# A change to a kernel

A Trainium2 kernel in raw Bass. Each change is traced through the code before it is run; then its result is given, and at the end why.

## The inputs

From the reference program:

~~~python
D_MODEL = 1024
BATCH = 1
SEQ = 512
DEPTH = 1
NORM_EPS = 1e-6
N_MOD = 6
RW_HEADS = 8
RW_HEAD_DIM = 64
RW_WIDTH = RW_HEADS * RW_HEAD_DIM
RW_DECAY_LORA = 64
RW_AAA_LORA = 64
RW_GATE_LORA = 128
RW_GN_EPS = 64e-5
RW_COLS = 3 * RW_WIDTH + RW_DECAY_LORA + RW_AAA_LORA + RW_GATE_LORA
NSA_HEADS = 8
NSA_KV_GROUPS = 2
NSA_HPG = NSA_HEADS // NSA_KV_GROUPS
NSA_HEAD_DIM = 64
NSA_WIDTH = NSA_HEADS * NSA_HEAD_DIM
NSA_KV_WIDTH = NSA_KV_GROUPS * NSA_HEAD_DIM
NSA_N_BRANCH = 3
NSA_COLS = NSA_WIDTH + 6 * NSA_KV_WIDTH + NSA_N_BRANCH * NSA_HEADS
CMP_LEN = 32
CMP_STRIDE = 16
CMP_RATIO = CMP_LEN // CMP_STRIDE
CMP_HIDDEN = 256
SEL_BLK = 64
SEL_RATIO = SEL_BLK // CMP_STRIDE
SEL_TOPN = 16
WINDOW = 512
Q_BLK = 128
ROPE_THETA = 10000.0
MASK_NEG = -1e30
SEL_FORCE = 1e9
N_BRANCHES = 2
MERGE_COLS = N_BRANCHES * D_MODEL
IN_COLS = RW_COLS + NSA_COLS + MERGE_COLS
N_EXPERT_GROUPS = 4
EXPERTS_PER_GROUP = 8
N_EXPERTS = N_EXPERT_GROUPS * EXPERTS_PER_GROUP
~~~

The reference program's inputs, by name, type and shape:

~~~text
x: float32 [1, 512, 1024]
c: float32 [1, 1024]
w_ada: float32 [1, 1024, 6144]
b_ada: float32 [1, 6144]
norm_mix_g: float32 [1, 1024]
w_in: float32 [1, 1024, 5144]
rwkv_mu: float32 [1, 1792]
rwkv_w0: float32 [1, 512]
rwkv_w2: float32 [1, 64, 512]
rwkv_a0: float32 [1, 512]
rwkv_a2: float32 [1, 64, 512]
rwkv_g2: float32 [1, 128, 512]
rwkv_kk: float32 [1, 512]
rwkv_ka: float32 [1, 512]
rwkv_rk: float32 [1, 8, 64]
rwkv_ln_w: float32 [1, 512]
rwkv_ln_b: float32 [1, 512]
cmp_pe_k: float32 [1, 32, 64]
cmp_w1_k: float32 [1, 2048, 256]
cmp_w2_k: float32 [1, 256, 64]
cmp_pe_v: float32 [1, 32, 64]
cmp_w1_v: float32 [1, 2048, 256]
cmp_w2_v: float32 [1, 256, 64]
p_rwkv: float32 [1, 512, 1024]
p_nsa: float32 [1, 512, 1024]
w_out: float32 [1, 1024, 1024]
norm_ffn_g: float32 [1, 1024]
w_router_grp: float32 [1, 1024, 4]
b_router_grp: float32 [1, 4]
w_router_exp: float32 [1, 1024, 32]
b_router_exp: float32 [1, 32]
moe_w_gate: float32 [1, 32, 1024, 512]
moe_w_up: float32 [1, 32, 1024, 512]
moe_w_down: float32 [1, 32, 512, 1024]
norm_final_g: float32 [1024]
~~~

## The kernel

This version passes the check below. Parts that the changes do not touch are left out, as marked.

~~~python
from contextlib import ExitStack
import numpy as np
import concourse.bass as bass
from concourse import mybir
P = 128
D = 1024
T = 512
NT = T // P
KD = D // P
RW = 512
HEADS = 8
HD = 64
# ... lines 13 to 21 left out
NG = 4
# ... lines 23 to 38 left out
def constants():
# ... lines 40 to 48 left out
        same = (i[:, None] % HD // (2 * m)) == (half_of[None, :] // (2 * m))
        parts[f"lvl{n}"] = same & (i[:, None] % (2 * m) < m) & (half_of[None, :] % (2 * m) >= m)
    parts["lvlid"] = i[:, None] % HD == half_of[None, :]
# ... lines 52 to 77 left out
    at, cols, n, common = {}, [], 0, 0
    for k in sorted(parts, key=late):
        at[k] = (n, n + parts[k].shape[1])
# ... lines 81 to 120 left out
def build(nc, A, out):
    consts_np, at, NC = constants()
    units = stream_units(A)
    index = {name: n for n, (name, _) in enumerate(units)}
# ... lines 125 to 127 left out
    for n, (_, parts) in enumerate(units):
# ... lines 129 to 134 left out
    with ExitStack() as top:
        stage_sems = []
        def sem(name):
            stage_sems.append(nc.alloc_semaphore(name))
            return stage_sems[-1]
# ... lines 140 to 148 left out
        more = []
# ... lines 150 to 153 left out
        ps = top.enter_context(nc.psum_tensor("ps", [P, 8, 512], F32))
# ... lines 155 to 162 left out
        s_const = sem("s_const")
# ... lines 164 to 189 left out
        def norm_mod(ctx, tag, src, u, uT, g_row, junk, shift, scale, keep_rows):
            s_sq, s_sc, s_rt, s_u, s_uT, s_ev, s_row = (sem(f"{tag}_{x}") for x in
# ... lines 192 to 229 left out
            def evacuate(eng, i):
                for b in range(2):
                    eng.wait_ge(s_uT, 2 * i + b + 1)
                    eng.activation(uT[:, 4 * b:4 * b + 4, P * i:P * i + P],
                                   ps[:, (2 * i + b) % 4, :].rearrange("p (k t) -> p k t", k=4),
                                   ACT.Copy).then_inc(s_ev, 1)
# ... lines 236 to 303 left out
        s_c, s_h, s_small = sem("s_c"), sem("s_h"), sem("s_small")
        s_csig, s_dve, s_bf, s_par, s_parT = sem("s_csig"), sem("s_dve"), sem("s_bf"), sem("s_par"), sem("s_parT")
        s_acc, s_modp, s_mod, s_zp, s_ze, s_zbz, s_shift = (sem(f"s_{x}") for x in
            "acc modp mod zp ze zbz shift".split())
        c_ld, c_pe, c_kc, c_blk, c_g1, c_th, c_h, c_kT, c_dve, c_v0 = (
            sem(f"c_{n}") for n in "ld pe kc blk g1 th h kT dve v0".split())
        s_gd = [sem(f"s_gd{n}") for n in range(2)]
        (w_ld, w_th, w_kk, w_sq, w_ss, w_lp, w_e, w_rk, w_use, w_b, w_A, w_rn, w_pool, w_job,
         w_jobA, w_jobD) = (
            sem(f"w_{n}") for n in "ld th kk sq ss lp e rk use b A rn pool job jobA jobD".split())
# ... lines 314 to 323 left out
        last_of = {u: n for n, (_, u, _, _) in enumerate(ztiles) if u}
# ... lines 325 to 335 left out
        job_at = {(kind, c): k for k, (_, kind, c) in enumerate(jobs)}
        by_act = [sum(kind in "HVWAU" for _, kind, _ in jobs[:k + 1]) for k in range(len(jobs))]
        by_dve = [sum(kind in "SBPKC" for _, kind, _ in jobs[:k + 1]) for k in range(len(jobs))]
        def jobs_after(n, kinds):
            return [(k, kind, c) for k, (at_, kind, c) in enumerate(jobs) if at_ == n and kind in kinds]
        def side(k):
            return ps[:, 6 + k % 2, :]
        scan_at, outs_at, exp_at = ({a: c for c, a in enumerate(t)} for t in
                                    ((18, 20, 22, 28), (19, 21, 23, 29), (18, 20, 22, 28)))
        with nc.Block() as block:
# ... lines 346 to 364 left out
            def _(pool):
# ... lines 366 to 381 left out
                for n, name in enumerate(("k", "v")):
# ... lines 383 to 404 left out
                for i in range(NT):
                    pool.wait_ge(s_ze, 21 + i)
                    for b in range(2):
# ... lines 408 to 411 left out
                        cos = C("cos")[:, 32 * i:32 * i + 32].unsqueeze(1).to_broadcast([P, 4, 32])
                        sin = C("sin")[:, 32 * i:32 * i + 32].unsqueeze(1).to_broadcast([P, 4, 32])
# ... lines 414 to 420 left out
                for n in range(2):
                    for half in range(2):
                        for g in range(2):
                            src = kc2[:, n, g, :].rearrange("p (m r x) -> p r m x", r=8, x=2)
                            link(pool.tensor_tensor(blk[n][:, 8 * half:8 * half + 8, g, :],
                                                    src[:, :, half:half + NCMP, 0],
                                                    peT[:, n, 8 * half:8 * half + 8].unsqueeze(2)
                                                    .to_broadcast([P, 8, NCMP]), ALU.add))
# ... lines 429 to 431 left out
            def _(act):
# ... lines 433 to 439 left out
                for u in range(4):
                    act.wait_ge(s_modp, u + 1)
                    act.activation(mod[:, u // 2, 512 * (u % 2):512 * (u % 2) + 512], ps[:, 4 + u % 2, :],
                                   ACT.Copy).then_inc(s_mod, 1)
                act.wait_ge(s_parT, 1)
                act.activation(par[:, :], ps[:, 6, 0:34], ACT.Copy).then_inc(s_mod, 1)
# ... lines 446 to 448 left out
                for n, (kind, _, i, _) in enumerate(ztiles):
# ... lines 450 to 471 left out
                    act.activation(dst, src, ACT.Sigmoid if kind == "zg" else ACT.Copy).then_inc(s_ze, 1)
# ... lines 473 to 492 left out
                    for k, kind, c in jobs_after(n, "HVWA"):
# ... lines 494 to 496 left out
                        elif kind == "V":
                            act.activation(vt[:, :, P * c:P * c + P], side(k).rearrange("p (i d) -> p i d", i=NT),
                                           ACT.Copy).then_inc(w_jobA, 1)
# ... lines 500 to 519 left out
                    for u in ada_later[n]:
                        act.wait_ge(s_modp, u + 1)
                        act.activation(mod[:, u // 2, 512 * (u % 2):512 * (u % 2) + 512], ps[:, 4 + u % 2, :],
                                       ACT.Copy).then_inc(s_mod, 1)
# ... lines 524 to 527 left out
            def _(dve):
# ... lines 529 to 556 left out
                def scan_and_key(c):
# ... lines 558 to 565 left out
                    link(dve.tensor_tensor(lp[:, :, 1:], cum, mid.to_broadcast([P, NT, P]), ALU.subtract))
# ... lines 567 to 569 left out
                    t0, t1 = zd[:, 0:T], tmp[:, c % 2, :]
# ... lines 571 to 574 left out
                    dve.scalar_tensor_tensor(t1, rT[:, c, :], par[:, 30 + c:31 + c], kT_[:, c, :], ALU.mult, ALU.mult)\
# ... lines 576 to 587 left out
                def compressed_hidden(k, c):
# ... lines 589 to 601 left out
                    else:
# ... lines 603 to 605 left out
                        for t in range(2):
                            dve.tensor_copy(hidv[:, t, :, :, 0:NCMP], h3v[:, t, :, :].unsqueeze(2)
                                            .to_broadcast([P, 2, 4, NCMP])).then_inc(c_h, 1)
# ... lines 609 to 617 left out
                for n in range(len(ztiles) + 1):
# ... lines 619 to 656 left out
                    if zg0 + 4 <= n < zg0 + 4 + NT:
# ... lines 658 to 663 left out
                        cos = C("cos")[:, 32 * m:32 * m + 32].unsqueeze(1).to_broadcast([P, 16, 32])
                        sin = C("sin")[:, 32 * m:32 * m + 32].unsqueeze(1).to_broadcast([P, 16, 32])
# ... lines 666 to 670 left out
            def _(pe):
                pe.wait_ge(s_const, 16)
                pe.wait_ge(s_c, 32)
                def spread_mod(u):
# ... lines 675 to 682 left out
                    pe.matmul(ps[:, 4 + u % 2, :], C("ident")[0:12, u:u + 1].to_broadcast([12, P]), bada[:, :],
# ... lines 684 to 744 left out
                for n, (kind, name, i, c0) in enumerate(ztiles):
# ... lines 746 to 799 left out
        (a_bf, a_qT, a_q, a_kT, a_k, a_sc, a_dve, a_cad, a_csub, a_cex, a_cp, a_cT, a_cTe, a_S, a_mx, a_ex, a_rc, a_scl, a_TR,
         a_evD, a_evA, a_PV, a_o, a_oe) = (
            sem(f"a_{n}") for n in ("bf qT q kT k sc dve cad csub cex cp cT cTe S mx ex rc scl TR "
                                    "evD evA PV o oe").split())
# ... lines 804 to 809 left out
        with nc.Block() as block:
# ... lines 811 to 825 left out
            def _(dve):
# ... lines 827 to 829 left out
                for g in range(2):
                    gt = gate[:, :, :].rearrange("p i (h b) -> p i h b", b=3)[:, :, 4 * g:4 * g + 4, 0]
                    link(dve.tensor_tensor(gseen[:, g, :, :], gt, C("cseen").unsqueeze(2).to_broadcast([P, NT, CT]), ALU.mult))
# ... lines 833 to 839 left out
                def compressed(step):
                    for g in range(2):
                        if step == 0:
                            dve.wait_ge(a_sc, 1)
                            mask = C("cmask").rearrange("p (i n) -> p i n", i=NT).unsqueeze(2).to_broadcast([P, NT, CT, 32])
# ... lines 845 to 849 left out
                        elif step == 2:
                            dve.tensor_tensor(rows(g), rows(g), cmx[:, g, :].unsqueeze(2).to_broadcast([P, NT * CT, 32]),
# ... lines 852 to 858 left out
                        elif step == 4:
                            dve.tensor_tensor(rows(g), rows(g), csum[:, g, :].unsqueeze(2).to_broadcast([P, NT * CT, 32]),
# ... lines 861 to 880 left out
            def _(act):
                for i in range(NT):
                    act.wait_ge(a_qT, i + 1)
                    act.activation(qT[:, :, P * i:P * i + P], ps[:, i, :].rearrange("p (j t) -> p j t", j=CT),
                                   ACT.Copy, scale=HD ** -0.5).then_inc(a_q, 1)
                for t in range(NI + LAG + 2):
# ... lines 887 to 900 left out
                    if 0 <= e < NI and e % 2 == 1:
# ... lines 902 to 904 left out
                        act.activation(probT[e % 2][:, :, 0:rows_of(e)], ps[:, 4:6, 0:rows_of(e)], ACT.Copy).then_inc(a_evA, 1)
                    if t == 7:
                        act.wait_ge(a_cT, 1)
                        act.activation(pcT[:, :, :], ps[:, 4:6, :], ACT.Copy).then_inc(a_cTe, 1)
                    o = (t - LAG - 1) // GI - 1
                    if o >= 0 and (t - LAG - 1) % GI == 0:
                        act.wait_ge(a_o, o + 1)
                        act.activation(ynT[:, o, :], ps[:, 6 + o % 2, :], ACT.Copy).then_inc(a_oe, 1)
# ... lines 913 to 982 left out
                        evicted(t - LAG - 1)
                        for g in range(2):
                            for i in range(NT):
                                ins = pe.transpose(ps[:, 4 + g, P * i:P * i + P], pcs[:, g, P * i:P * i + P], ident)
                        ins.then_inc(a_cT, 1)
                        pe.wait_ge(a_cTe, 1)
                    if 0 <= t - LAG < NI:
                        turned(t - LAG)
                    if 0 <= t - LAG - 1:
                        weighted(t - LAG - 1)
        stage2.close()
        attn.close()
        end_stage()
        stage3 = top.enter_context(ExitStack())
        def L8(name):
            a_, b_ = at[name]
            return late[:, a_ - NC:b_ - NC]
        lnw = alloc(stage3, "lnw", [P, RW])
        lnb = alloc(stage3, "lnb", [P, RW])
        g2 = alloc(stage3, "g2", [P, RW])
        zeros = alloc(stage3, "zeros", [P, D])
        yb = alloc(stage3, "yb", [P, RW])
        hm = alloc(stage3, "hm", [P, NT, HEADS])
        hv = alloc(stage3, "hv", [P, NT, HEADS])
        hs_ = alloc(stage3, "hs_", [P, NT, HEADS])
        yc, ysq = zeros[:, 0:RW], zeros[:, RW:D]
        q_ld, q_z, q_yc, q_sq, q_v, q_s, q_yb, q_done = (sem(f"q_{n}") for n in "ld z yc sq v s yb done".split())
        def yr(i):
            return zrT[:, 8:12, P * i:P * i + P]
        def by_head(ap):
            return ap.rearrange("p (h d) -> p h d", d=HD)
        def by_tile(ap):
            return ap.rearrange("p (c t) -> p c t", c=CT)
        def norm_step(dve, link, i, step):
            m_ = hm[:, i, :].rearrange("p (c b) -> p c b", b=2)
            y4 = y[:, i, :, :].rearrange("p c (b d) -> p c b d", b=2)
            if step == 0:
                if i == 0:
                    dve.wait_ge(q_z, 16)
                else:
                    dve.wait_ge(q_done, i)
                link(dve.tensor_reduce(m_, y4, AX, ALU.add))
                link(dve.tensor_scalar(m_, m_, 1.0 / HD, None, ALU.mult))
                dve.tensor_tensor(yc.rearrange("p (c b d) -> p c b d", b=2, d=HD), y4,
                                  m_.unsqueeze(3).to_broadcast([P, CT, 2, HD]), ALU.subtract).then_inc(q_yc, 1)
            elif step == 1:
                dve.wait_ge(q_sq, i + 1)
                link(dve.tensor_reduce(hv[:, i, :], by_head(ysq), AX, ALU.add))
                dve.tensor_scalar(hv[:, i, :], hv[:, i, :], 1.0 / HD, 64e-5, ALU.mult, ALU.add).then_inc(q_v, 1)
            elif step == 2:
                dve.wait_ge(q_s, i + 1)
                link(dve.reciprocal(hs_[:, i, :], hs_[:, i, :]))
                link(dve.tensor_tensor(by_head(yc), by_head(yc), hs_[:, i, :].unsqueeze(2).to_broadcast([P, HEADS, HD]),
                                       ALU.mult))
            elif step == 3:
                dve.wait_ge(q_ld, 48)
                link(dve.tensor_tensor(yc, yc, lnw[:, :], ALU.mult))
            else:
                dve.wait_ge(q_yb, i + 1)
                dve.tensor_tensor(yr(i), by_tile(yc), by_tile(yb[:, :]), ALU.add).then_inc(q_done, 1)
        def norm_square(act, i):
            act.wait_ge(q_yc, i + 1)
            act.activation(ysq, yc, ACT.Square).then_inc(q_sq, 1)
        def norm_root(act, i):
            act.wait_ge(q_v, i + 1)
            act.activation(hs_[:, i, :], hv[:, i, :], ACT.Sqrt).then_inc(q_s, 1)
        def norm_bonus(pool, link, i):
            pool.wait_ge(q_ld, 48)
            if i:
                pool.wait_ge(q_done, i)
            link(pool.tensor_tensor(by_head(yb[:, :]), by_head(vt[:, i, :]),
                                    bonus[:, i, :].unsqueeze(2).to_broadcast([P, HEADS, HD]), ALU.mult))
            pool.tensor_tensor(yb[:, :], yb[:, :], lnb[:, :], ALU.add).then_inc(q_yb, 1)
        chunk = top.enter_context(ExitStack())
        y = rT.rearrange("p c (i t) -> p i c t", i=NT)
        gb = [alloc(chunk, f"gb{q_}", [P, 2, 4, 2, P]) for q_ in range(2)]
        gk = [alloc(chunk, f"gk{q_}", [P, 2, 4, 2, P]) for q_ in range(2)]
        xf = [alloc(chunk, f"xf{q_}", [P, 2, 4, P]) for q_ in range(2)]
        ld, lm, xm, xt, t1 = ([alloc(chunk, f"{n}{q_}", [P, 2, 4, HD]) for q_ in range(2)]
                              for n in ("ld", "lm", "xm", "xt", "t1"))
# ... lines 1063 to 1070 stand in the diff
        NLV = 5
        halves = (slice(0, HD), slice(HD, P))
        def nth(k, q_, n):
            return 2 * NLV * k + 2 * (n - 1) + q_ + 1
        def b_load(c, m, p_):
            return 16 * (c // 2) + 4 * (c % 2) + 2 * m + p_
        def k_load(c, m, p_):
            return b_load(c, m, p_) + 8
        def b_bank(c, m, p_):
            if c < 2:
                return 4 * c + 2 * m + p_
            return (0, 1)[p_] if (c, m) == (3, 0) else (3, 7)[p_]
        def spread8(ap):
            return ap.unsqueeze(1).unsqueeze(1).to_broadcast([ap.shape[0], 2, 4, HD])
        def wide8(bank):
            return ps[:, bank, :].rearrange("p (b j t) -> p b j t", b=2, j=4)
        with nc.Block() as block:
            @block.sync
            def _(sp):
                sp.dma_start(lnw[:, :], A["rwkv_ln_w"][0].partition_broadcast(P)).then_inc(q_ld, 16)
                sp.dma_start(lnb[:, :], A["rwkv_ln_b"][0].partition_broadcast(P)).then_inc(q_ld, 16)
                sp.dma_start(g2[:, :], A["rwkv_g2"][0]).then_inc(q_ld, 16)
                sp.wait_ge(q_ld, 48)
            @block.gpsimd
            def _(pool):
                link = Chain(pool, g_pool)
                link(pool.memset(zeros[:, :], 0.0))
                pool.dma_start(y_dram[NPAIR * P:, :].rearrange("(b p) d -> p b d", p=P),
                               zeros[:, :].unsqueeze(1).to_broadcast([P, OVER, D])).then_inc(q_z, 16)
                for q_ in range(2):
                    pool.memset(xf[q_][halves[1], :, :, 0:HD], 0.0).then_inc(g_xf0, 1)
                def level(k, q_, n):
                    if n == 1:
                        c = 2 * k + q_
# ... lines 1105 to 1114 stand in the diff
                        pool.wait_ge(g_t1, nth(k, q_, n - 1))
                    pool.tensor_tensor(lm[q_][:, :, :, :], ld[q_][:, :, :, :], spread8(L8(f"lvl{n}")), ALU.mult)\
                        .then_inc(g_lm, 1)
                for n in range(1, NLV + 1):
                    for q_ in range(2):
                        level(0, q_, n)
                for n in range(1, NLV + 1):
                    for q_ in range(2):
                        level(1, q_, n)
                    if n == 1:
                        norm_bonus(pool, link, 0)
                for i in range(1, NT - 1):
                    norm_bonus(pool, link, i)
            @block.vector
            def _(dve):
                link = Chain(dve, g_dve)
                a_ = at["incl"][0]
                mask = cst[:, a_:a_ + 2 * P].unsqueeze(1).to_broadcast([P, 2, 2 * P])
                def gram_out(dst, load, bank, m, p_):
                    dve.wait_ge(g_gr, load + 1)
                    dve.tensor_tensor(dst[:, p_, 2 * m:2 * m + 2, :, :].rearrange("p j a t -> p j (a t)"),
                                      ps[:, bank, :].rearrange("p (j n) -> p j n", j=2), mask, ALU.mult).then_inc(g_ge, 1)
                def b_out(c, m):
                    for p_ in range(2):
                        gram_out(gb[c % 2], b_load(c, m, p_), b_bank(c, m, p_), m, p_)
                def k_out(c, m):
                    for p_ in range(2):
                        gram_out(gk[c % 2], k_load(c, m, p_), 6 + p_, m, p_)
# ... lines 1143 to 1150 stand in the diff
                    dve.tensor_tensor(t1[q_][:, :, :, :], wide8(q_), spread8(L8("lvlid")), ALU.add).then_inc(g_t1e, 1)
                def normed(i, step):
                    if step == 0:
                        dve.wait_ge(g_ye, 2 * (i + 1))
                    norm_step(dve, link, i, step)
                def w_out(c):
                    dve.wait_ge(g_w, c + 1)
                    for p_ in range(2):
                        link(dve.tensor_copy(wsb.rearrange("p (j b) d -> p b j d", b=2)[:, p_, :, :],
                                             ps[:, 0 + p_, 0:256].rearrange("p (j d) -> p j d", j=4)))
                    dve.sem_inc(g_we, 1)
                def state_out(c):
                    dve.wait_ge(g_s, c + 1)
                    for p_ in range(2):
                        r0 = HD * p_
                        new = ps[r0:r0 + HD, 6, :].rearrange("p (c n) -> p c n", c=CT)[:, :, r0:r0 + HD]
                        st = state[r0:r0 + HD, :, :]
                        if c:
                            link(dve.tensor_tensor(st, st, new, ALU.add))
                            new = st
                        link(dve.tensor_tensor(st, new, carry[r0:r0 + HD, :, c:c + 1].to_broadcast([HD, CT, HD]),
                                               ALU.mult))
                    dve.sem_inc(g_se, 1)
                b_out(0, 0)
                b_out(0, 1)
                b_out(1, 0)
                first_xt(0)
                b_out(1, 1)
                first_xt(1)
                behind = {1: [(0, 0)], 2: [(0, 1)], 3: [(0, 2), (0, 3)], 4: [(0, 4), (1, 0)], 5: [(1, 1)]}
                for k in range(2):
                    for n in range(1, NLV + 1):
                        for q_ in range(2):
                            first_half(q_, k, n)
                        if n < NLV:
                            k_out(2 * k + (n - 1) // 2, (n - 1) % 2)
                        for i, step in behind[n] if k else ():
                            normed(i, step)
                    for q_ in range(2):
                        dve.wait_ge(g_t2, 2 * k + q_ + 1)
                        r = halves[1]
                        dve.tensor_copy(t1[q_][r, :, :, :], wide8(q_)[r, :, :, :]).then_inc(g_t2e, 1)
                    if k:
                        normed(1, 2)
                    w_out(2 * k)
                    if k:
                        normed(1, 3)
                        normed(1, 4)
                    state_out(2 * k)
                    w_out(2 * k + 1)
                    if k == 0:
                        dve.wait_ge(g_y, 1)
                        b_out(2, 0)
                        state_out(1)
                        b_out(2, 1)
                        dve.wait_ge(g_y, 2)
                        b_out(3, 0)
                        first_xt(2)
                        b_out(3, 1)
                        first_xt(3)
                for step in range(5):
                    normed(2, step)
            @block.scalar
# ... lines 1214 to 1223 stand in the diff
                    for q_ in range(2):
                        act.wait_ge(g_x0, 2 * k + q_ + 1)
                        act.activation(xm[q_][:, :, :, :], wide8(2 + q_), ACT.Copy).then_inc(g_x0e, 1)
                    for n in range(1, NLV + 1):
                        for q_ in range(2):
                            act.wait_ge(g_x, nth(k, q_, n))
                            act.activation(xm[q_][:, :, :, :], wide8(2 + q_), ACT.Copy).then_inc(g_xe, 1)
                            act.wait_ge(g_xt, nth(k, q_, n))
                            if n < NLV:
                                act.activation(xt[q_][:, :, :, :], wide8(4 + q_), ACT.Copy).then_inc(g_xte, 1)
                            else:
                                for b in range(2):
                                    ins = act.activation(xf[q_][halves[b], :, :, HD * b:HD * b + HD],
                                                         wide8(4 + q_)[halves[b], :, :, :], ACT.Copy)
                                ins.then_inc(g_xte, 1)
                        if k and n in (1, 4):
                            norm_square(act, n // 4)
                        elif k and n in (2, 5):
                            norm_root(act, n // 4)
                    for q_ in range(2):
                        act.wait_ge(g_x2, 2 * k + q_ + 1)
                        act.activation(xf[q_][halves[0], :, :, HD:P], wide8(4 + q_)[halves[0], :, :, :], ACT.Copy)\
                            .then_inc(g_x2e, 1)
                    for c in (2 * k, 2 * k + 1):
                        for m in range(2):
                            act.wait_ge(g_kb, 2 * c + m + 1)
                            act.activation(kb[:, m, :], ps[:, 6 + m, :], ACT.Copy).then_inc(g_kbe, 1)
                        act.wait_ge(g_u, c + 1)
                        act.activation(usb, ps[:, 2, :].rearrange("p (h d) -> p h d", h=HEADS), ACT.Copy).then_inc(g_ue, 1)
                        if c == NT - 1:
                            norm_square(act, c - 1)
                        act.wait_ge(g_y, c + 1)
                        for p_ in range(2):
                            act.activation(y[:, c, :, HD * p_:HD * p_ + HD],
                                           ps[:, 4 + p_, 0:256].rearrange("p (j d) -> p j d", j=4), ACT.Copy)\
                                .then_inc(g_ye, 1)
                        if c == NT - 1:
                            norm_root(act, c - 1)
                        if c == 1:
                            lower(2)
                            lower(3)
            @block.tensor
            def _(pe):
                ident = C("ident")
                ar = zrT[:, :, :].rearrange("p t (c n) -> p t c n", c=NT)
                def gram(c, of, m, banks):
                    for j in range(2):
                        ct = 2 * m + j
                        for p_ in range(2):
                            r = halves[p_]
                            src = bt[r, ct, P * c:P * c + P] if of == "b" else zrT[r, 4 + ct, P * c:P * c + P]
                            ins = pe.matmul(ps[:, banks[p_], 256 * j:256 * j + 256], src, ar[r, ct:ct + 9:8, c, :],
                                            start=True, stop=True)
                            if j:
# ... lines 1278 to 1294 stand in the diff
                            if n == 1:
                                pe.wait_ge(g_x0e, 2 * k + q_ + 1)
# ... lines 1297 to 1303 stand in the diff
                            if k and n == 1:
                                pe.wait_ge(g_se, 2)
                            gram(c, "k", m, (6, 7))
                        for q_ in range(2):
                            pe.wait_ge(g_t1e, nth(k, q_, n))
                            if n > 1:
# ... lines 1310 to 1317 stand in the diff
                            for j in range(4):
                                o = HD * (4 * b_ + j)
                                ins = pe.matmul(ps[halves[1], q_, o:o + HD], gb[q_][halves[0], b_, j, 1, HD:P],
                                                xm[q_][halves[0], b_, j, :], start=True, stop=True)
                        ins.then_inc(g_t2, 1)
                    for q_ in range(2):
                        pe.wait_ge(g_t2e, 2 * k + q_ + 1)
                        pe.wait_ge(g_xte, nth(k, q_, NLV))
                        for b_ in range(2):
                            for j in range(4):
                                o = HD * (4 * b_ + j)
                                ins = pe.matmul(ps[halves[0], 4 + q_, o:o + HD], t1[q_][halves[1], b_, j, :],
                                                xf[q_][halves[1], b_, j, HD:P], start=True, stop=True)
                        ins.then_inc(g_x2, 1)
                def by_state(c, rows, banks, first, last):
                    for h_ in range(HEADS):
                        ct, p_ = h_ // 2, h_ % 2
                        r = halves[p_]
                        ins = pe.matmul(ps[:, banks[p_], HD * ct:HD * ct + HD], zrT[r, rows + ct, P * c:P * c + P],
                                        state[r, ct, :], start=(first and ct == 0), stop=(last and ct == CT - 1))
                    return ins
                def by_gram(g_, a_, rhs, banks, first, last):
                    for h_ in range(HEADS):
                        ct, p_ = h_ // 2, h_ % 2
                        ins = pe.matmul(ps[:, banks[p_], HD * ct:HD * ct + HD], g_[:, p_, ct, a_, :], rhs(h_),
                                        start=(first and ct == 0), stop=(last and ct == CT - 1))
                    return ins
                def recur(c):
                    q_ = c % 2
                    value = lambda h_: vt[:, c, HD * h_:HD * h_ + HD]
                    pe.wait_ge(g_ge, 16 * (c // 2 + 1))
                    ins = by_gram(gk[q_], 1, value, (0, 1), True, c == 0)
                    if c:
                        pe.wait_ge(g_se, c)
                        ins = by_state(c, 8, (0, 1), False, True)
                    ins.then_inc(g_w, 1)
                    for m in range(2):
                        for ct in range(CT):
                            src = (zrT[:, 4 + ct, P * c:P * c + P], bt[:, ct, P * c:P * c + P])[m]
                            ins = pe.transpose(ps[:, 6 + m, P * ct:P * ct + P], src, ident)
                        ins.then_inc(g_kb, 1)
                    pe.wait_ge(g_we, c + 1)
                    pe.wait_ge(g_xf0, 2)
                    pe.wait_ge(g_x2e, 2 * (c // 2 + 1))
                    for h_ in range(HEADS):
                        ins = pe.matmul(ps[:, 2, HD * h_:HD * h_ + HD], xf[q_][:, h_ % 2, h_ // 2, :], wsb[:, h_, :],
                                        start=True, stop=True)
                    ins.then_inc(g_u, 1)
                    if c % 2:
                        pe.wait_ge(g_ye, 2 * c)
                    if c:
                        by_state(c, 0, (4, 5), True, False)
                    by_gram(gk[q_], 0, value, (4, 5), c == 0, False)
                    pe.wait_ge(g_kbe, 2 * (c + 1))
                    if c == 1:
                        b_gram(2, 0)
                    pe.wait_ge(g_ue, c + 1)
                    if c < NT - 1:
                        for ct in range(CT):
                            o = ps[:, 6, P * ct:P * ct + P]
                            pe.matmul(o, kb[:, 1, P * ct:P * ct + P], usb[:, 2 * ct:2 * ct + 2, :], start=True, stop=False)
                            ins = pe.matmul(o, kb[:, 0, P * ct:P * ct + P], vt[:, c, P * ct:P * ct + P], start=False,
                                            stop=True)
                        ins.then_inc(g_s, 1)
                    by_gram(gb[q_], 0, lambda h_: usb[:, h_, :], (4, 5), False, True).then_inc(g_y, 1)
                    if c == 1:
                        pe.wait_ge(g_ge, b_load(2, 1, 0))
                        b_gram(2, 1)
                        b_gram(3, 0)
                        pe.wait_ge(g_ge, b_load(3, 0, 0))
                        b_gram(3, 1)
                for m in range(2):
                    b_gram(0, m)
                for m in range(2):
                    b_gram(1, m)
                inverse(0)
                recur(0)
                recur(1)
                inverse(1)
                recur(2)
                recur(3)
                pe.wait_ge(g_ye, 2 * NT)
        chunk.close()
        q_g, q_fin, q_dve, q_pool = (sem(f"q_{n}") for n in "g fin dve pool".split())
        with nc.Block() as block:
            @block.gpsimd
# ... lines 1404 to 1453 left out
        (m_yT, m_yTe, m_p, m_mg, m_mT, m_mTe, m_o, m_h, m_dve, m_h0, m_g, m_wr, m_lg) = (
            sem(f"m_{n}") for n in "yT yTe p mg mT mTe o h dve h0 g wr lg".split())
        m_gt = [sem(f"m_gt{n}") for n in range(2)]
# ... lines 1457 to 1472 left out
        ge = rb("ge", [P, NT, NG])
# ... lines 1474 to 1480 left out
        rx, ex, sx, kx, mx_, bx, px, ox, qx = (rb(n, [P, 2, NT]) for n in "r e s k m b p o q".split())
# ... lines 1482 to 1488 left out
        r_a, r_b, r_e, r_oh, r_rk, r_dve, r_at, r_tab, r_sl, r_ov, r_row = (
            sem(f"r_{n}") for n in "a b e oh rk dve at tab sl ov row".split())
# ... lines 1491 to 1495 left out
        x_in = [sem(f"x_in{q_}") for q_ in range(2)]
        y_st = [sem(f"y_st{q_}") for q_ in range(2)]
        e_idx, e_xT, e_xe, e_g, e_sl, e_u, e_hd, e_hT, e_he, e_d, e_y, e_seen = (
            sem(f"e_{n}") for n in "idx xT xe g sl u hd hT he d y seen".split())
        v_ld, v_idx, v_x, v_xT, v_xe, v_g, v_sl, v_hd, v_hT, v_he, v_d, v_y, v_st, v_seen = (
            sem(f"v_{n}") for n in "ld idx x xT xe g sl hd hT he d y st seen".split())
# ... lines 1502 to 1552 left out
        f_in = [sem(f"f_in{n}") for n in range(2 * NT)]
        f_ld, f_eps, f_h, f_sq, f_rt, f_o, f_out, f_dve = (sem(f"f_{n}") for n in "ld eps h sq rt o out dve".split())
        out_t = out[0].rearrange("(i p) d -> i p d", p=P)
        with nc.Block() as block:
# ... lines 1557 to 1652 left out
            def _(act):
                for n in range(NT):
                    act.wait_ge(m_yT, n + 1)
                    act.activation(yrT[:, :, P * n:P * n + P], ps[:, n, :].rearrange("p (j t) -> p j t", j=4), ACT.Copy)\
                        .then_inc(m_yTe, 1)
                for n in range(8):
                    act.wait_ge(m_mT, n + 1)
                    act.activation(mgT[:, 4 * (n % 2):4 * (n % 2) + 4, P * (n // 2):P * (n // 2) + P],
                                   ps[:, (4 if n < 6 else 2) + n % 2, :].rearrange("p (k t) -> p k t", k=4), ACT.Copy)\
# ... lines 1662 to 1670 left out
                act.activation(ge[:, :, :], ge[:, :, :], ACT.Exp).then_inc(r_e, 1)
# ... lines 1672 to 1679 left out
                def finish(b, it=None):
# ... lines 1681 to 1683 left out
                    act.activation(hdT, ps[:, 6, :].rearrange("p (j t) -> p j t", j=4), ACT.Copy).then_inc(e_he, 1)
# ... lines 1685 to 1711 left out
            def _(dve):
# ... lines 1713 to 1743 left out
                def wide(ap, n):
                    return ap.unsqueeze(2).to_broadcast([P, NT, n])
                def over_tiles(ap, n):
                    return ap.unsqueeze(1).to_broadcast([P, NT, n])
                def over_both(ap):
                    return ap.unsqueeze(1).to_broadcast([P, 2, NT, E])
# ... lines 1750 to 1754 left out
                TT(ge[:, :, :], lgg, wide(gmax[:, :], NG), ALU.subtract).then_inc(r_a, 1)
# ... lines 1756 to 1805 left out
                link(TT(oh_blk[:, :, :], C("iota")[:, 0:NBLK].unsqueeze(1).to_broadcast([P, 2 * NT, NBLK]),
                        bq.unsqueeze(2).to_broadcast([P, 2 * NT, NBLK]), ALU.is_equal))
                TS(at_block[:, :, 0, :], oh_blk[:, :, :], C("place"), None, ALU.mult).then_inc(r_at, 1)
                TT(at_block[:, :, 1, :], oh_blk[:, :, :], C("tile_of").unsqueeze(2).to_broadcast([P, 2 * NT, NBLK]),
# ... lines 1810 to 1816 left out
                link(dve.tensor_reduce(gsum[:, :], ge[:, :, :], AX, ALU.add))
# ... lines 1818 to 1821 left out
                link(TT(in0[:, :, :], ovi[0:1, :].unsqueeze(1).to_broadcast([1, OVER, E]),
                        C("iota")[0:1, 0:OVER].unsqueeze(2).to_broadcast([1, OVER, E]), ALU.is_le))
# ... lines 1824 to 2089 left out
~~~

## The check

Each version is built for the chip and then run in the instruction-level simulator with its race detector on. The run must end, and the outputs must be finite and agree with the reference within bounds. A version can fail by a data race, a semaphore race, a deadlock, NaN or inf, wrong values, a read of memory that it has not written, or a refusal by the build. The simulator fills memory that was never written with NaN and refuses most reads of bytes that still belong to an earlier tile. The race detector takes semaphore waits and drains, with what follows from them, as order. Queue order serves between TensorE's matmuls and transposes, except in the row-tile case below; on another engine it does not order a compute instruction's write after an earlier compute instruction's read, whatever the distance. It also counts as data races, when nothing orders them, two engines on one PSUM bank and 32-partition quadrant, reads included; two matmuls from different row tiles of one tiling mode into one bank and quadrant; and two Pool instructions in which different Q7 cores both read or both write the same 16 partitions, the cores being counted from each operand's start partition. A wait on an engine's compute instruction covers its earlier compute instructions. Most reads of SBUF or PSUM bytes last written under another tensor's name are refused, padding included.

## Change 1, to the kernel above

~~~diff
--- before.py
+++ after.py
@@ -1063,8 +1063,8 @@
         kb = alloc(chunk, "kb", [P, 2, RW])
         state = alloc(chunk, "state", [P, CT, HD])
         wsb, usb = (alloc(chunk, n, [P, HEADS, HD])[:, :, :] for n in ("wsb", "usb"))
-        g_gr, g_ge, g_ldA, g_ldP, g_xf0, g_xt0, g_x0, g_x0e, g_lm, g_t1, g_t1e, g_x, g_xe, g_xt, g_xte = (
-            sem(f"g_{n}") for n in "gr ge ldA ldP xf0 xt0 x0 x0e lm t1 t1e x xe xt xte".split())
+        g_gr, g_ge, g_ldA, g_xf0, g_xt0, g_x0, g_x0e, g_lm, g_t1, g_t1e, g_x, g_xe, g_xt, g_xte = (
+            sem(f"g_{n}") for n in "gr ge ldA xf0 xt0 x0 x0e lm t1 t1e x xe xt xte".split())
         g_t2, g_t2e, g_x2, g_x2e = (sem(f"g_{n}") for n in "t2 t2e x2 x2e".split())
         g_kb, g_kbe, g_w, g_we, g_u, g_ue, g_y, g_ye, g_s, g_se, g_dve, g_pool = (
             sem(f"g_{n}") for n in "kb kbe w we u ue y ye s se dve pool".split())
@@ -1105,10 +1105,8 @@
                         pool.wait_ge(g_ge, b_load(c, 1, 1) + 1)
                         if q_ or k:
                             pool.wait_ge(g_lm, nth(k, q_, n) - 1)
-                        r = halves[1]
-                        pool.tensor_copy(ld[q_][r, :, :, :], gb[q_][r, :, :, 1, HD:P]).then_inc(g_ldP, 1)
-                        pool.wait_ge(g_ldP, c + 1)
-                        pool.wait_ge(g_ldA, c + 1)
+                        for b, r in enumerate(halves):
+                            link(pool.tensor_copy(ld[q_][r, :, :, :], gb[q_][r, :, :, 1, HD * b:HD * b + HD]))
                         if k:
                             pool.wait_ge(g_t1, nth(0, q_, NLV))
                     else:
@@ -1143,8 +1141,7 @@
                 def first_xt(c):
                     t = xt[c % 2][:, :, :, :]
                     dve.wait_ge(g_ldA, c + 1)
-                    dve.wait_ge(g_ldP, c + 1)
-                    link(dve.tensor_tensor(t, ld[c % 2][:, :, :, :], spread8(L8("lvl0")), ALU.mult))
+                    link(dve.tensor_tensor(t, t, spread8(L8("lvl0")), ALU.mult))
                     dve.tensor_tensor(t, t, spread8(L8("lvlid")), ALU.add).then_inc(g_xt0, 1)
                 def first_half(q_, k, n):
                     dve.wait_ge(g_t1, nth(k, q_, n))
@@ -1214,10 +1211,11 @@
             def _(act):
                 def lower(c):
                     act.wait_ge(g_ge, b_load(c, 1, 1) + 1)
-                    if c >= 2:
-                        act.wait_ge(g_lm, nth(0, c % 2, NLV))
-                    r = halves[0]
-                    act.activation(ld[c % 2][r, :, :, :], gb[c % 2][r, :, :, 1, 0:HD], ACT.Copy).then_inc(g_ldA, 1)
+                    for odd in range(2):
+                        for b in range(2):
+                            ins = act.activation(xt[c % 2][halves[b ^ odd], :, odd::2, :],
+                                                 gb[c % 2][halves[b], :, odd::2, 1, HD * b:HD * b + HD], ACT.Copy)
+                    ins.then_inc(g_ldA, 1)
                 lower(0)
                 lower(1)
                 for k in range(2):
@@ -1278,17 +1276,19 @@
                                 ins.then_inc(g_gr, 1)
                 def b_gram(c, m):
                     gram(c, "b", m, [b_bank(c, m, p_) for p_ in range(2)])
-                def blocks(bank, lhs, rhs):
+                def blocks(bank, lhs, rhs, swapped_in, swapped_out):
                     for b_ in range(2):
                         for j in range(4):
-                            for r in halves:
-                                ins = pe.matmul(ps[r, bank, HD * (4 * b_ + j):HD * (4 * b_ + j) + HD], lhs[r, b_, j, :],
+                            for b in range(2):
+                                r = halves[b ^ (j % 2 if swapped_in else 0)]
+                                o = halves[b ^ (j % 2 if swapped_out else 0)]
+                                ins = pe.matmul(ps[o, bank, HD * (4 * b_ + j):HD * (4 * b_ + j) + HD], lhs[r, b_, j, :],
                                                 rhs(r, b_, j), start=True, stop=True)
                     return ins
                 def inverse(k):
                     for q_ in range(2):
                         pe.wait_ge(g_xt0, 2 * k + q_ + 1)
-                        blocks(2 + q_, xt[q_], lambda r, b_, j: L8("lvlid")[r, :]).then_inc(g_x0, 1)
+                        blocks(2 + q_, xt[q_], lambda r, b_, j: L8("lvlid")[r, :], True, False).then_inc(g_x0, 1)
                     for n in range(1, NLV + 1):
                         for q_ in range(2):
                             pe.wait_ge(g_lm, nth(k, q_, n))
@@ -1297,7 +1297,7 @@
                                 pe.wait_ge(g_ge, b_load(2 * k + 1, 0, 1) + 1)
                             else:
                                 pe.wait_ge(g_xe, nth(k, q_, n - 1))
-                            blocks(q_, lm[q_], lambda r, b_, j: xm[q_][r, b_, j, :]).then_inc(g_t1, 1)
+                            blocks(q_, lm[q_], lambda r, b_, j: xm[q_][r, b_, j, :], False, True).then_inc(g_t1, 1)
                         if n < NLV:
                             c, m = 2 * k + (n - 1) // 2, (n - 1) % 2
                             pe.wait_ge(g_ge, k_load(c, m, 0))
@@ -1310,8 +1310,8 @@
                                 pe.wait_ge(g_xte, nth(k, q_, n - 1))
                             elif k:
                                 pe.wait_ge(g_ye, 4)
-                            blocks(2 + q_, xt[q_], lambda r, b_, j: t1[q_][r, b_, j, :]).then_inc(g_x, 1)
-                            blocks(4 + q_, t1[q_], lambda r, b_, j: xt[q_][r, b_, j, :]).then_inc(g_xt, 1)
+                            blocks(2 + q_, xt[q_], lambda r, b_, j: t1[q_][r, b_, j, :], True, False).then_inc(g_x, 1)
+                            blocks(4 + q_, t1[q_], lambda r, b_, j: xt[q_][r, b_, j, :], True, n < NLV).then_inc(g_xt, 1)
                     for q_ in range(2):
                         pe.wait_ge(g_xe, nth(k, q_, NLV))
                         for b_ in range(2):
~~~

### Trace

1. The diff, in order.
 - Semaphores: `g_ldP` is dropped from names and string.
 - Pool `level`, n == 1: one upper-half copy plus the waits on `g_ldP` and `g_ldA` become two linked `tensor_copy` calls that fill both halves of `ld[q_]` from `gb[q_]`.
 - DVE `first_xt`: the `g_ldP` wait goes, and the multiply by `lvl0` now works in place on `xt[c % 2]`.
 - ACT `lower`: the `g_lm` wait for c >= 2 goes. Four activations write `xt[c % 2]` from `gb[c % 2]`, with odd j stored in the opposite partition half. One `g_ldA` increment follows.
 - PE `blocks`: takes `swapped_in` and `swapped_out`. Input half `r` and output half `o` may now differ. It touches banks 2+q_, q_ and 4+q_.
 - PE `inverse`: four call sites pass (True, False), (False, True), (True, False) and (True, `n < NLV`).

2. Semaphore counts. `g_ldP` has three printed uses (an increment, a Pool wait, a DVE wait) and all three are removed. `g_ldA` rises by 1 per `lower(c)`, for c = 0, 1, 2, 3, and `first_xt(c)` waits for c+1. The increment sits on the last of four activations, and a wait on an engine's compute instruction covers its earlier compute instructions. The counts agree.

3. Contents of `xt`. For odd = 0, b = 0: partitions 0-63, j = 0, 2, from `gb` rows 0-63, columns 0:64. For odd = 0, b = 1: partitions 64-127, j = 0, 2, from rows 64-127, columns 64:128. For odd = 1, b = 0: partitions `halves[1]`, j = 1, 3, from rows 0-63. For odd = 1, b = 1: partitions `halves[0]`, j = 1, 3, from rows 64-127. Together the four writes cover all of [P, 2, 4, HD], so the in-place DVE read meets no unwritten byte. The masks `lvl0` and `lvlid` depend on `i % HD`, so they are the same in either half. Each operand takes its partitions from dim 0 and starts at 0 or 64. The in-place operands start in the same quadrant.

4. Does the removed `g_lm` wait leave `lower(2)` racing? It now writes `xt[0]` and no longer writes `ld`. The last reader of `xt[0]` in round k = 0 is `blocks(4 + 0, ...)` at n = 5, which increments `g_xt`. ACT has already passed `act.wait_ge(g_xt, nth(k, q_, n))` with nth(0, 0, 5) = 9 before it reaches c == 1. The DVE access in `first_xt(0)` precedes `g_xt0`, which PE waits for before that product. The reload of `xt` is ordered. The source is guarded by `act.wait_ge(g_ge, b_load(c, 1, 1) + 1)`.

5. Pool's `ld`. Pool is now its only writer and, in the printed code, its only reader through the `lm` multiply. The copies are linked, and before them stands `pool.wait_ge(g_lm, nth(k, q_, n) - 1)`: for k = 1, q_ = 0 this is nth(1, 0, 1) - 1 = 10, so all ten earlier `lm` products have finished. Each copy keeps one partition half on both sides, hence the same cores. The removed `g_ldA` wait in Pool guarded bytes ACT no longer writes.

6. `blocks` for the first call, `blocks(2 + q_, xt[q_], ..., True, False)`, q_ = 0, bank 2, b_ = 0.
 - j = 0, b = 0: r = partitions 0-63, o = 0-63. Row tile 0, column tile 0.
 - j = 0, b = 1: r = 64-127, o = 64-127. Row tile 64, column tile 64.
 - j = 1, b = 0: r = `halves[0 ^ 1]` = 64-127, o = `halves[0]` = 0-63. Row tile 64, column tile 0, columns 64:128 of bank 2.
 - j = 1, b = 1: r = 0-63, o = 64-127. Row tile 0, column tile 64.
 The operands K = 64 and M = 64 put all four in one tiling mode. The data are right: the odd-j block stored in the other half is multiplied by `L8("lvlid")[r, :]` from the same half and lands unswapped.

7. Are the writes at (j = 0, b = 0) and (j = 1, b = 0) allowed to be close together? Both write bank 2, quadrants 0 and 1. One comes from row tile 0, the other from row tile 64. The Trainium skill's PSUM page says that different row tiles cannot access the same PSUM bank at the same time and that software must synchronise them; it records a collision error or silently wrong sums for two such TensorE writes into one bank and quadrant. Disjoint columns do not help, since the collision is by bank and quadrant. TensorE queue order is the only order available, and the check excludes it across row tiles. Inside `blocks` there is no wait: the loops run from matmul to matmul, and `.then_inc(g_x0, 1)` is attached only to the last. The two writes are unordered.

8. Did the earlier form have this property? It used `for r in halves` with `ps[r, bank, ...]` and `lhs[r, ...]`, so row tile and column tile were always equal: quadrants 0-1 got only row tile 0, and quadrants 2-3 only row tile 64. `gram` and `by_state` also use different row halves, but choose `banks[p_]`, so each row tile has its own bank. The change breaks this separation.

9. The other calls. `blocks(q_, lm[q_], ..., False, True)`: j = 0, b = 0 gives row 0 to output 0; j = 1, b = 1 gives r = 64-127, o = `halves[1 ^ 1]` = 0-63. Same conflict, banks 0 and 1. `blocks(2 + q_, xt[q_], t1...)` repeats step 6. `blocks(4 + q_, ..., True, n < NLV)` for n = 1..4 has r = o and is clean; at n = 5 it is (True, False) and mixes row tiles in banks 4 and 5.

10. Values, apart from the conflict. `lm` and `xm` are unswapped, so the product written with `swapped_out` makes `t1` swapped, matching `xt`. The product of `xt` and `t1` returns unswapped to `xm`. `xt` stays swapped until n = 5, where it comes out unswapped for `xf`. The `lvlid` addition to `t1` does not depend on the half. The later `t1[q_][r]` copy and the `g_x2` product use a fresh unswapped result. The algebra is consistent.

11. Weighing. Waits can all be met, every read byte has a writer, and the swapped layout is algebraically sound. The fault is in `blocks`: matmuls of row tiles 0 and 64 go into the same bank and quadrants back to back with no semaphore between. It occurs first in `inverse(0)` at bank 2, on every schedule, before any output exists to compare. The forecast is a reported data race of the PSUM bank kind.

Verdict before the run: it fails with a data race (chance of passing: 3 in 100).

### Result

The version failed with a data race.

~~~text
PsumBankConflict: PSUM bank conflict (core 0): PE WRITE(ps) and the earlier PE WRITE(ps) both use PSUM bank 2, partitions 0-31, and nothing orders them: the earlier instruction is PE instruction #1072 and engine PE is only synchronized with PE instructions through #1067. PSUM collision: two Tensor Engine matmuls from different row tiles (stationary operands at SBUF partitions 0 and 64, tiling mode 64x64) write the same PSUM bank quadrant (partitions 0-63 and 0-63) without ordering. The PE array runs different row tiles of one tiling mode concurrently; on trn2 this is NRT error 1004 (PSUM_COLLISION) at 4 or more fp32 columns per matmul and silently wrong sums at 1-2 columns.
Prior Instruction I-3662 :  PE Matmult wait:S[g_xt0]>=1 out=[dt.float32@ps_set+1024:[[4096, 64], [1, 64]]] in=[dt.float32@late_set+384:[[448, 64], [1, 64]], dt.float32@xt0_set:[[512, 64], [1, 64]]] start_tensor_calc=True stop_tensor_calc=True tile_size=(64, 64) tile_position=(0, 0) 
Current Instruction I-3664 :  PE Matmult out=[dt.float32@ps_set+1088:[[4096, 64], [1, 64]]] in=[dt.float32@late_set+29056:[[448, 64], [1, 64]], dt.float32@xt0_set+32832:[[512, 64], [1, 64]]] start_tensor_calc=True stop_tensor_calc=True tile_size=(64, 64) tile_position=(64, 0) 
  F
~~~

## Trying a fix

Step 7 found it: I-3662 and I-3664 are its j = 0 and j = 1, b = 0 writes to bank 2. A repair must order even j before odd j in every mixed call of step 9; a semaphore does so, since banks 0 to 7 are all in use.

~~~diff
--- before.py
+++ after.py
@@ -1066,5 +1066,5 @@
         g_gr, g_ge, g_ldA, g_xf0, g_xt0, g_x0, g_x0e, g_lm, g_t1, g_t1e, g_x, g_xe, g_xt, g_xte = (
             sem(f"g_{n}") for n in "gr ge ldA xf0 xt0 x0 x0e lm t1 t1e x xe xt xte".split())
-        g_t2, g_t2e, g_x2, g_x2e = (sem(f"g_{n}") for n in "t2 t2e x2 x2e".split())
+        g_t2, g_t2e, g_x2, g_x2e, g_half = (sem(f"g_{n}") for n in "t2 t2e x2 x2e half".split())
         g_kb, g_kbe, g_w, g_we, g_u, g_ue, g_y, g_ye, g_s, g_se, g_dve, g_pool = (
             sem(f"g_{n}") for n in "kb kbe w we u ue y ye s se dve pool".split())
@@ -1277,7 +1277,12 @@
                 def b_gram(c, m):
                     gram(c, "b", m, [b_bank(c, m, p_) for p_ in range(2)])
+                turns = []
                 def blocks(bank, lhs, rhs, swapped_in, swapped_out):
-                    for b_ in range(2):
-                        for j in range(4):
+                    for odd in range(2):
+                        if odd and swapped_in != swapped_out:
+                            ins.then_inc(g_half, 1)
+                            turns.append(odd)
+                            pe.wait_ge(g_half, len(turns))
+                        for b_, j in ((b_, j) for b_ in range(2) for j in range(odd, 4, 2)):
                             for b in range(2):
                                 r = halves[b ^ (j % 2 if swapped_in else 0)]
~~~

Even j has r = o and odd j has r opposite to o, so each phase gives a quadrant one row tile, and the wait on `g_half` separates the phases. Later calls reuse a bank only after its evacuation. `g_half` replaces the dropped `g_ldP`, so the semaphore total is the original one. Each wait counts increments already issued by PE, so it can be met. The remaining risk is a fault in the swapped layout or Pool copies that the first report hid. Chance of passing: 88 in 100.

The patched version passed the check.

The pass confirms that ordering even j before odd j in the mixed calls cures the fault in the simulator; the patched version was not run on a chip. The try's "must order even j before odd j" is too strict, since separate banks would also keep the row tiles apart. "since banks 0 to 7 are all in use" does not force a semaphore: for one `q_`, banks `q_` and `2 + q_` are used in alternation, with evacuation waits between, and could be paired for the calls that write them.

## Why change 1 failed

The deciding rule, from the message and the Trainium skill's PSUM page, is that row tiles of one tiling mode may run together and must not share a bank and quadrant unordered. Before the change, `for r in halves` used one `r` for both sides, so within a `blocks` call each quadrant saw one row tile. A chip would be harmed: each matmul writes 64 fp32 columns, and the page measures error 1004 from 4 columns up.

The trace in hindsight. The forecast was right, by the right cause: step 6 enumerated r and o, and step 7 named the pair, bank and quadrants reported. Recounted, nth(0, 0, 5) = 9, nth(1, 0, 1) - 1 = 10 and the three removed uses of `g_ldP` hold. Step 9's conflicts in banks 0, 1, 4 and 5 were not reported, since the run stopped at the first; the patched version puts its wait into those calls too. Its pass supports steps 3 to 5 and step 10 in the simulator: the swapped `xt` layout, the dropped `g_lm` wait, Pool's filling of `ld` and the unswapped output at n = 5 are all kept there, though none was tested alone. Step 3's remark on the masks leans on left-out lines for the value of `m`, and step 5's "linked" on the left-out `Chain`; the forecast needs neither.

To carry over. When a change lets a matmul's input partitions differ from its output partitions, list row tile, bank and output quadrant for every matmul that no wait separates; two row tiles of one tiling mode that write one bank and quadrant need an order beyond the queue, such as a semaphore wait, or separate banks or quadrants.
